# Transformer layer with delta-rule attention, forgetting attention and mixture of experts

A Trainium2 kernel in raw Bass, and a series of changes to it. Each change is traced through the code, then its result is given.

The kernel runs one layer in raw Bass, with a separate program for each engine inside one block. The sync engine streams weights into an eight-slot part of `ring`, and later loads expert weights into its 20 units. The tensor engine multiplies into eight PSUM banks, while the scalar and vector engines read the banks out, apply activations and masks, and write the operands for the next step. The expert phase walks 16 pairs of experts per round with 64 slots for each expert, gathers tokens by one-hot matmuls, and scatters weighted results into banks 0 to 3; further rounds run when an expert has more than 64 tokens. Named semaphores, counted up through the whole kernel, order the engines against each other and each engine against its own earlier instructions.

## The inputs

The reference program's inputs, by name, type and shape:

~~~text
x: float32 [1, 256, 1024]
c: float32 [1, 1024]
w_ada: float32 [1, 1024, 6144]
b_ada: float32 [1, 6144]
g_norm1: float32 [1, 1024]
w_in: float32 [1, 1024, 5644]
conv_w: float32 [1, 4, 1536]
a_log: float32 [1, 4]
dt_bias: float32 [1, 4]
g_onorm: float32 [1, 128]
b_fgate: float32 [1, 4]
w_o_delta: float32 [1, 512, 1024]
w_o_fox: float32 [1, 512, 1024]
w_out: float32 [1, 1024, 1024]
g_norm2: float32 [1, 1024]
w_router: float32 [1, 1024, 32]
b_router: float32 [1, 32]
w_gate_up: float32 [1, 32, 1024, 2048]
b_gate_up: float32 [1, 32, 2048]
w_down: float32 [1, 32, 1024, 1024]
b_down: float32 [1, 32, 1024]
g_final: float32 [1024]
~~~

## The kernel

This version passes the check below. Parts that the changes do not touch are left out, as marked.

~~~python
from contextlib import ExitStack
import concourse.bass as bass
from concourse import mybir
F32 = mybir.dt.float32
U32 = mybir.dt.uint32
ALU = mybir.AluOpType
ACT = mybir.ActivationFunctionType
AX = mybir.AxisListType
P = 128
BIG = 1e30
def mask_columns():
    kept = [("ident", P), ("iota_slot", 64), ("iota_expert", 32), ("rms_eps", 1), ("one", 1)]
    early = [("cum_chunk", P), ("suffix_chunk", P), ("cum_all", P), ("ones", P), ("before", P),
             ("outside_strict", P), ("outside_incl_t", P), ("fox_open", P), ("fox_outside", P)]
    early += [(f"level{s}", P) for s in range(6)]
    out = []
    for pack in (kept, early):
        at, d = 0, {}
        for name, w in pack:
            d[name] = (at, w)
            at += w
        out.append((d, at))
    return out
def layer_kernel(nc, x, c, w_ada, b_ada, g_norm1, w_in, conv_w, a_log, dt_bias, g_onorm, b_fgate,
                 w_o_delta, w_o_fox, w_out, g_norm2, w_router, b_router, w_gate_up, b_gate_up,
                 w_down, b_down, g_final, kept_masks, early_masks, out):
    T, D = x.shape[1], x.shape[2]
    KD = D // P
    TT = T // P
    HD = g_onorm.shape[1]
    H = a_log.shape[1]
    CH = 64
    NCH = T // CH
    E = w_router.shape[2]
    FF = w_down.shape[2]
    SLOTS = 64
    PAIRS = E // 2
    TOPK = 4
    SCALE = float(HD) ** -0.5
    LIMIT, ALPHA = 7.0, 1.702
    EPS = 1e-6
    UNIT = 2048
    NSTREAM = 8
    LEVELS = 6
    QKV = 3 * H * HD
    W = H * HD
    COL_Z = QKV
    COL_SMALL = COL_Z + W
    COL_FOX = COL_SMALL + 2 * H
    COL_F = COL_FOX + 3 * W
    COL_GATES = COL_F + H
    (KEPT, NKEPT), (EARLY, NEARLY) = mask_columns()
    with ExitStack() as ctx:
        ring = ctx.enter_context(nc.sbuf_tensor("ring", [P, 20, UNIT], F32))
        PERSIST = 12240
        kept = ctx.enter_context(nc.sbuf_tensor("kept", [P, PERSIST], F32))
        ps = ctx.enter_context(nc.psum_tensor("ps", [P, 8, 512], F32))
        sems = {}
        def S(name):
            if name not in sems:
                sems[name] = ctx.enter_context(nc.semaphore(name))
            return sems[name]
        flat = ring[:, :, :].rearrange("p u n -> p (u n)")
        def arena(at, n):
            return flat[:, NSTREAM * UNIT + at:NSTREAM * UNIT + at + n]
        def keep(at, n):
            return kept[:, at:at + n]
# ... lines 68 to 103 left out
        RAW = T + 3
# ... lines 105 to 114 left out
        attn_t = arena(21412, 1024).rearrange("p (t h n) -> p t h n", t=TT, h=H)
        tmp = arena(22436, 2048)
        Lm = arena(5120, 1024).rearrange("p (t h n) -> p t h n", t=TT, h=H)
        Mm = arena(6144, 1024).rearrange("p (t h n) -> p t h n", t=TT, h=H)
# ... lines 119 to 122 left out
        dec_a = arena(23460, 1024).rearrange("p (t h n) -> p t h n", t=TT, h=H)
        u_sb = dec_l
        w_t = dec_a
        state = Lm[:, 0]
        vnew = Mm
        o_sb = Rm
# ... lines 129 to 131 left out
        def km(name):
            a, w = KEPT[name]
            return masks_kept[:, a:a + w]
        def em(name, w=None):
            a, w0 = EARLY[name]
            return masks_early[:, a:a + (w or w0)]
        ident = km("ident")
        _at = [0]
        def sm(n):
            _at[0] += n
            assert _at[0] <= 400
            return small[:, _at[0] - n:_at[0]]
# ... lines 144 to 152 left out
        A1, A2 = sm(8), sm(8)
        fmax, fsum = sm(8).rearrange("p (t h) -> p t h", t=TT), sm(8).rearrange("p (t h) -> p t h", t=TT)
        oss = sm(8).rearrange("p (t h) -> p t h", t=TT)
        brout = sm(32)
# ... lines 157 to 165 left out
        BCVEC = {"c": 0, "b_ada": KD, "g1": 7 * KD, "g2": 8 * KD, "conv": 9 * KD, "go": 9 * KD + 48}
        vrows = tmp[:, 0:P]
        def vec(name, i=0, n=1):
            return vecs[:, BCVEC[name] + i:BCVEC[name] + i + n]
        def extra_rounds(eng, one_round):
            eng.wait_ge(S("rounds_ready"), 1)
            n = eng.value_load(rounds_u[0:1, 0:1], min_val=0, max_val=T // SLOTS - 1)
            with eng.If(n > 0):
                with eng.Fori(1, n + 1) as q:
                    one_round(q)
        def bank(b, a=0, n=512):
            return ps[:, b, a:a + n]
        win3 = w_in[0].rearrange("(k p) n -> p k n", p=P)
        def ada_unit(part, k):
            return w_ada[0, k * P:(k + 1) * P, part * UNIT:(part + 1) * UNIT], None
        def win_unit(col):
            return win3[:, :, col:col + 256], ("p (k n) -> p k n", dict(k=KD))
        def rows_unit(w, r0, kk):
            return (w[0, r0:r0 + kk * P, :].rearrange("(k p) n -> p k n", p=P), ("p (k n) -> p k n", dict(k=kk)))
        UNITS = [("ada0", k, ada_unit(0, k)) for k in range(KD)]
# ... lines 186 to 195 left out
        NUNITS = len(UNITS)
        UNIT_AT = {(name, i): n for n, (name, i, _) in enumerate(UNITS)}
        def unit_sb(n):
            return ring[:, n % NSTREAM, :]
        def unit_arrived(pe, name, i):
            n = UNIT_AT[(name, i)]
            pe.wait_ge(S(f"slot_in{n % NSTREAM}"), 16 * (n // NSTREAM + 1))
            return unit_sb(n)
        STREAMED = [16 * len(range(k, NUNITS, NSTREAM)) for k in range(NSTREAM)] + [0] * 12
        def expert_chunk_sem(u):
            return S(f"slot_in{u}")
        block = ctx.enter_context(nc.Block())
        @block.sync
        def _(sp):
            for n, (_, _, (src, view)) in enumerate(UNITS):
                if n >= NSTREAM:
                    sp.wait_ge(S("unit_used"), n - NSTREAM + 1)
                dst = unit_sb(n)
                if view:
                    dst = dst.rearrange(view[0], **view[1])
                sp.dma_start(dst, src).then_inc(S(f"slot_in{n % NSTREAM}"), 16)
            def load_gu(e, par, k):
                sp.dma_start(ring[:, par * KD + k, :], w_gate_up[0, e, k * P:(k + 1) * P, :]).then_inc(
                    expert_chunk_sem(par * KD + k), 16)
            def load_dn(e, j):
                sp.dma_start(ring[:, 16 + j, :].rearrange("p (k n) -> p k n", k=2),
                             w_down[0, e, j * 256:(j + 1) * 256, :].rearrange("(k p) n -> p k n", p=P)).then_inc(
                    expert_chunk_sem(16 + j), 16)
            assert UNIT_AT[("wo_delta", 0)] % NSTREAM == 6 and NUNITS % NSTREAM == 6
            sp.wait_ge(S("y_ps"), 8)
            for k in (6, 7, 0, 1):
                load_gu(0, 0, k)
            sp.wait_ge(S("out_ps"), 4)
            for k in (2, 3, 4, 5):
                load_gu(0, 0, k)
            sp.wait_ge(S("bdown_used"), 1)
            sp.wait_ge(S("top_exp"), 1)
            sp.wait_ge(S("gates_t_ready"), 1)
            for j in range(4):
                load_dn(0, j)
            for k in range(KD):
                load_gu(1, 1, k)
            for j in range(4):
                sp.wait_ge(S("dn_used"), j + 1)
                load_dn(1, j)
            def load_pair(I, i):
                for par in range(2):
                    for k in range(KD):
                        sp.wait_ge(S("gu_used"), I * 16 + (par * KD - 16 + k + 1))
                        load_gu(i * 2 + par, par, k)
                    for j in range(4):
                        sp.wait_ge(S("dn_used"), I * 8 + (par * 4 - 4 + j + 1))
                        load_dn(i * 2 + par, j)
            with sp.Fori(1, PAIRS) as i:
                load_pair(i, i)
            def one_round(q):
                I0 = q * PAIRS
                with sp.Fori(0, PAIRS) as i:
                    load_pair(I0 + i, i)
            extra_rounds(sp, one_round)
            sp.wait_ge(S("gt2b_ready"), 1)
            sp.dma_start(flat[:, 1024:2048], g_final.partition_broadcast(P)).then_inc(S("gfin_in"), 16)
        @block.tensor
        def _(pe):
            def mm(dst, lhsT, rhs, start, stop):
                return pe.matmul(dst, lhsT, rhs, start=start, stop=stop, skip_group_check=True)
# ... lines 262 to 269 left out
            def ada(part, b):
                for k in range(KD):
                    w = unit_arrived(pe, f"ada{part}", k)
                    for q in range(4):
                        last = mm(ps[32 * q:32 * q + 32, b, :], cb[:, k, :], w[:, 512 * q:512 * q + 512],
                                  k == 0, k == KD - 1)
                    last.then_inc(S("unit_used"), 1)
            def mod_transposes(part, b):
                pe.wait_ge(S("mod_rows_sb"), part + 1)
                for s in range(4):
                    last = pe.transpose(bank(b, s * P, P), mod_rows[:, s * P:(s + 1) * P], ident)
                last.then_inc(S("mod_cols_ps"), 1)
            def column_sums(b, sq_k, n, sem):
                for k in range(n):
                    last = mm(bank(b, 0, T), em("ones"), sq_k(k), k == 0, k == n - 1)
                last.then_inc(S(sem), 1)
            pe.wait_ge(S("cb_ready"), 1)
            ada(0, 4)
# ... lines 288 to 324 left out
            mm(bank(2, 328, 8), em("cum_all"), g8[:, 1, :], True, False)
            mm(bank(2, 328, 8), em("ones"), g8[:, 0, :], False, True).then_inc(S("cums_ps"), 1)
            pe.wait_ge(S("gb_ready"), 1)
            for h in range(H):
# ... lines 329 to 386 left out
            for s in range(1, LEVELS):
                pe.wait_ge(S("U_ready"), s)
                pe.wait_ge(S("M_ready"), s)
                for t in range(TT):
                    for h in range(H):
# ... lines 392 to 403 left out
            project("gates", LEVELS)
            pe.wait_ge(S("U_ready"), LEVELS)
            for t in range(TT):
                for h in range(H):
# ... lines 408 to 423 left out
            for n in range(NCH):
                t, r = n // 2, (n % 2) * CH
                rows = slice(r, r + CH)
                toks = slice(n * CH, (n + 1) * CH)
                pe.wait_ge(S("state_ready"), n + 1)
                for h in range(H):
                    last = mm(ps[rows, 2, h * P:(h + 1) * P], w_t[:, t, h, rows], state[:, h, :], True, True)
# ... lines 431 to 486 left out
            pe.wait_ge(S("xsq_ready"), 2)
            column_sums(2, lambda k: tmp.rearrange("p (k n) -> p k n", k=KD)[:, k, :], KD, "xss_ps")
            for t in range(TT):
                for k in range(KD):
# ... lines 491 to 509 left out
            pe.wait_ge(S("chosen_ready"), 1)
            chosen = tmp[:, 0:64].rearrange("p (t e) -> p t e", t=TT)
            mm(bank(7, 0, E), em("before"), chosen[:, 0, :], True, True)
            mm(bank(7, E, E), em("before"), chosen[:, 1, :], True, False)
            mm(bank(7, E, E), em("ones"), chosen[:, 0, :], False, True)
            mm(bank(7, 2 * E, E), em("ones"), chosen[:, 0, :], True, False)
            mm(bank(7, 2 * E, E), em("ones"), chosen[:, 1, :], False, True).then_inc(S("route_ps"), 1)
            pe.wait_ge(S("gate_w_ready"), 1)
            for t in range(TT):
# ... lines 519 to 522 left out
            for t in range(TT):
                for d in range(2):
                    last = mm(bank(2 * t + d), scat[:, t * P:(t + 1) * P], ypair[:, d * 512:(d + 1) * 512],
                              True, False)
            last.then_inc(S("bdown_used"), 1)
            def gather(n):
                pe.wait_ge(S("onehot_ready"), n)
                for half in range(2):
                    b = 7 - half
                    for kk in range(4):
                        k = 4 * half + kk
                        for t in range(TT):
                            last = mm(bank(b, kk * P, P), h2tok[:, t, k * P:(k + 1) * P], onehot[:, t, :],
                                      t == 0, t == TT - 1)
                    last.then_inc(S("xg_ps"), 1)
            def gate_up(i, par):
                e = i * 2 + par
                pe.wait_ge(S("sel_ready"), e + 1)
                pe.wait_ge(S("gate_ready"), e)
                pe.wait_ge(S("up_ready"), e)
                for q in range(4):
                    mm(ps[64 * (q % 2):64 * (q % 2) + 64, 4 + q // 2, :], sel[:, par, :],
                       bias_gu[:, 512 * q:512 * q + 512], True, False)
                for k in range(KD):
                    pe.wait_ge(expert_chunk_sem(par * KD + k), i * 16 + (16 + STREAMED[par * KD + k]))
                    for q in range(4):
                        last = mm(ps[64 * (q % 2):64 * (q % 2) + 64, 4 + q // 2, :], xg[:, k, par * 64:par * 64 + 64],
                                  ring[:, par * KD + k, 512 * q:512 * q + 512], False, k == KD - 1)
                    last.then_inc(S("gu_used"), 1)
            def act_transposes(i, par):
                pe.wait_ge(S("act_ready"), i * 2 + (par + 1))
                for j in range(4):
                    last = pe.transpose(bank(7, j * P, P), gate_a[:, j * P:(j + 1) * P], ident)
                last.then_inc(S("act_t_ps"), 1)
            def down(i, par):
                e = i * 2 + par
                pe.wait_ge(S("act_t_ready"), e + 1)
                for j in range(4):
                    pe.wait_ge(expert_chunk_sem(16 + j), i * 32 + (par * 16 + 16))
                    for kk in range(2):
                        k = 2 * j + kk
                        lhsT = act_t[:, (k % 4) * P + (k // 4) * 64:(k % 4) * P + (k // 4) * 64 + 64]
                        for d in range(2):
                            last = mm(ps[64 * d:64 * d + 64, 6, :], lhsT,
                                      ring[:, 16 + j, kk * 1024 + d * 512:kk * 1024 + d * 512 + 512],
                                      k == 0, k == KD - 1)
                    last.then_inc(S("dn_used"), 1)
            def scat_transposes():
                for t in range(TT):
                    last = pe.transpose(bank(7, t * P, P), gated[:, t, :], ident)
                last.then_inc(S("scat_ps"), 1)
            def scatter(stop=False):
                for t in range(TT):
                    for d in range(2):
                        last = mm(bank(2 * t + d), scat[:, t * P:(t + 1) * P], ypair[:, d * 512:(d + 1) * 512],
                                  False, stop)
                last.then_inc(S("scattered"), 1)
            pe.wait_ge(S("slots_taken"), 1)
            pe.wait_ge(S("h2tok_taken"), 2)
            pe.wait_ge(S("bias_in"), 16)
            def pair(i, first, more):
                gate_up(i, 0)
                if not first:
                    pe.wait_ge(S("y_moved"), i * 4)
                    scatter()
                act_transposes(i, 0)
                down(i, 0)
                pe.wait_ge(S("gated_ready"), i + 1)
                scat_transposes()
                gate_up(i, 1)
                if more:
                    pe.wait_ge(S("y_moved"), i * 4 + 2)
                    pe.wait_ge(S("scat_ready"), i + 1)
                    gather(i + 2)
                    pe.wait_ge(S("xg_ready"), i * 2 + 4)
                act_transposes(i, 1)
                if not more:
                    pe.wait_ge(S("y_moved"), i * 4 + 2)
                down(i, 1)
            def one_round(q):
                I0 = q * PAIRS
                gather(I0 + 1)
                pe.wait_ge(S("xg_ready"), I0 * 2 + 2)
                pair(I0, True, True)
                with pe.Fori(1, PAIRS - 1) as i:
                    pair(I0 + i, False, True)
                pair(I0 + (PAIRS - 1), False, False)
                pe.wait_ge(S("y_moved"), I0 * 4 + 4 * PAIRS)
                pe.wait_ge(S("scat_ready"), I0 + PAIRS)
                scatter(True)
            one_round(0)
            extra_rounds(pe, one_round)
            pe.wait_ge(S("gt2b_ready"), 1)
            for k in range(KD):
                last = mm(bank(4 + k // 4, (k % 4) * P, P), flat[:, k * P:(k + 1) * P], ident, True, True)
            last.then_inc(S("gt2_ps"), 1)
        @block.scalar
        def _(act):
            chain = [0]
            def link(ins):
                chain[0] += 1
                ins.then_inc(S("act_chain"), 1)
                act.wait_ge(S("act_chain"), chain[0])
            A = act.activation
            act.dma_start(masks_kept, kept_masks).then_inc(S("small_in"), 16)
            act.dma_start(vrows[0:8, :], c[0].rearrange("(k p) -> k p", p=P)).then_inc(S("small_in"), 16)
# ... lines 629 to 643 left out
            act.wait_ge(S("vecs_t"), 1)
            A(tmp, xTf, ACT.Square).then_inc(S("xsq_ready"), 1)
            act.wait_ge(S("xss_ps"), 1)
            link(A(rstd, bank(5, 0, T), ACT.Ln, scale=1.0 / D, bias=km("rms_eps")))
# ... lines 648 to 666 left out
            def silu_qkv(u):
                act.wait_ge(S("conv_ready"), u + 1)
                return A(qkv[:, 2 * u:2 * u + 2, :], qkv[:, 2 * u:2 * u + 2, :], ACT.Silu)
# ... lines 670 to 687 left out
            for half in range(2):
                A(tmp[:, half * 1024:(half + 1) * 1024],
                  qkv[:, 4 * half:4 * half + 4, :].rearrange("p h n -> p (h n)"), ACT.Square).then_inc(
                    S("qk_sq_ready"), 1)
            take("fqk", 2)
# ... lines 693 to 696 left out
            for half in range(2):
                act.wait_ge(S("qk_ss_ps"), half + 1)
                dst = tmp[:, half * 1024:(half + 1) * 1024]
                link(A(dst[:, 0:512], bank(2), ACT.Ln, bias=km("rms_eps")))
                A(dst[:, 512:1024], bank(7), ACT.Ln, bias=km("rms_eps")).then_inc(S("qk_ss_taken"), 1)
# ... lines 702 to 712 left out
            take("gates", 0)
            for s in range(1, LEVELS):
                act.wait_ge(S("R_ps"), s)
                A(Rm[:, 0], bank(2).rearrange("p (h n) -> p h n", h=H), ACT.Copy)
                A(Rm[:, 1], bank(7).rearrange("p (h n) -> p h n", h=H), ACT.Copy).then_inc(S("R_ready"), 1)
                take("gates", s)
            take("gates", LEVELS)
            act.wait_ge(S("uw_ps"), 1)
            A(u_sb[:, 0], bank(2).rearrange("p (h n) -> p h n", h=H), ACT.Copy)
            A(u_sb[:, 1], bank(7).rearrange("p (h n) -> p h n", h=H), ACT.Copy).then_inc(S("uw_taken"), 1)
            act.wait_ge(S("uw_ps"), 2)
            A(w_t, ps[:, 3:5, :].rearrange("p t (h n) -> p t h n", h=H), ACT.Copy).then_inc(S("uw_taken"), 1)
            take("gates", LEVELS + 1)
            for t in range(TT):
                act.wait_ge(S("fox_max_ready"), t + 1)
                for h in range(H):
                    p = (fox_p0, fox_p1)[t][:, h, :]
                    last = A(p, p, ACT.Exp, bias=fmax[:, t, h:h + 1], accum_out=fsum[:, t, h:h + 1])
                last.then_inc(S("fox_exp"), 1)
            act.wait_ge(S("fox_ps"), 2)
            act.wait_ge(S("fox_s_taken"), 1)
            A(fox_pt0[:, 0:2, :], ps[:, 6, :].rearrange("p (h n) -> p h n", h=2), ACT.Copy)
            A(fox_pt0[:, 2:4, :], ps[:, 0, :].rearrange("p (h n) -> p h n", h=2), ACT.Copy).then_inc(
                S("fox_pt_ready"), 1)
            A(fox_pt1, bank(5).rearrange("p (h n) -> p h n", h=H), ACT.Copy).then_inc(S("fox_pt_ready"), 1)
            act.wait_ge(S("fox_ps"), 3)
            A(obT[:, 0:2, :], ps[:, 1, :].rearrange("p (h n) -> p h n", h=2), ACT.Copy)
            A(obT[:, 2:4, :], ps[:, 5, :].rearrange("p (h n) -> p h n", h=2), ACT.Copy).then_inc(S("obT_ready"), 1)
            for t in range(TT):
                act.wait_ge(S("o_ps"), t + 1)
                for h in range(H):
                    last = A(u_sb[:, t, h, :], bank(3 + t, h * P, P), ACT.Square,
                             accum_out=oss[:, t, h:h + 1])
            link(last)
            link(A(oss, oss, ACT.Ln, scale=1.0 / HD, bias=km("rms_eps")))
            A(oss, oss, ACT.Exp, scale=-0.5).then_inc(S("oss_ready"), 1)
            act.dma_start(wrout, w_router[0].rearrange("(k p) e -> p k e", p=P)).then_inc(S("wrout_in"), 16)
            act.wait_ge(S("x1_ready"), 1)
            A(tmp, xTf, ACT.Square).then_inc(S("xsq_ready"), 1)
            act.wait_ge(S("xss_ps"), 2)
            rs2 = tmp[:, 0:T]
            link(A(rs2, bank(2, 0, T), ACT.Ln, scale=1.0 / D, bias=km("rms_eps")))
            A(rs2, rs2, ACT.Exp, scale=-0.5).then_inc(S("rstd_ready"), 1)
# ... lines 756 to 769 left out
                    S("h2tok_taken"), 1)
            act.wait_ge(S("top_ready"), 1)
            for t in range(TT):
                last = A(top8[:, t, 0:TOPK], top8[:, t, 0:TOPK], ACT.Exp, bias=ssum[:, t:t + 1],
                         accum_out=ssum[:, 2 + t:3 + t])
            last.then_inc(S("top_exp"), 1)
            def take_xg(n):
                act.wait_ge(S("xg_ps"), n)
                A(xg[:, 0:4, :], bank(7).rearrange("p (k n) -> p k n", k=4), ACT.Copy).then_inc(S("xg_ready"), 1)
            def expert(i, par, more):
                e = i * 2 + par
                act.wait_ge(S("gate_ready"), e + 1)
                A(sig_a, gate_a, ACT.Sigmoid, scale=ALPHA).then_inc(S("sig_ready"), 1)
                if par == 1 and more:
                    take_xg(i * 2 + 3)
                act.wait_ge(S("act_t_ps"), e + 1)
                A(act_t, bank(7), ACT.Copy).then_inc(S("act_t_ready"), 1)
                act.wait_ge(S("dn_used"), e * 4 + 4)
                if par == 0:
                    act.wait_ge(S("scattered"), i)
                A(ypair[par * 64:par * 64 + 64, 0:512], ps[0:64, 6, :], ACT.Copy).then_inc(S("y_moved"), 1)
            act.wait_ge(S("bdown_used"), 1)
            def one_round(q):
                I0 = q * PAIRS
                take_xg(I0 * 2 + 1)
                with act.Fori(0, PAIRS - 1) as i:
                    for par in range(2):
                        expert(I0 + i, par, True)
                for par in range(2):
                    expert(I0 + (PAIRS - 1), par, False)
            one_round(0)
            extra_rounds(act, one_round)
            for t in range(TT):
                act.wait_ge(S("x2_ready"), t + 1)
                link(A(oss[:, 1, t:t + 1], oss[:, 0, t:t + 1], ACT.Ln, scale=1.0 / D, bias=km("rms_eps")))
                A(oss[:, 1, t:t + 1], oss[:, 1, t:t + 1], ACT.Exp, scale=-0.5).then_inc(S("rstd_ready"), 1)
            for t in range(TT):
                act.wait_ge(S("out_sb"), t + 1)
                act.dma_start(out[0, t * P:(t + 1) * P, :], flat[:, 2048 + t * D:2048 + (t + 1) * D]).then_inc(
                    S("out_done"), 16)
            act.wait_ge(S("out_done"), 16 * TT)
        @block.vector
        def _(dve):
            chain = [0]
            def link(ins):
                chain[0] += 1
                ins.then_inc(S("dve_chain"), 1)
                dve.wait_ge(S("dve_chain"), chain[0])
            TTn, TS, STT, CP = dve.tensor_tensor, dve.tensor_scalar, dve.scalar_tensor_tensor, dve.tensor_copy
            xTf = xT.rearrange("p k n -> p (k n)")
            dve.wait_ge(S("vecs_t"), 1)
            link(CP(vecs, bank(7, 0, 121)))
            CP(cb, vecs[:, 0:KD].unsqueeze(2).to_broadcast([P, KD, 32])).then_inc(S("cb_ready"), 1)
            dve.wait_ge(S("x_t"), 2)
            CP(xTf[:, 0:1024].rearrange("p (b n) -> p b n", b=2), ps[:, 0:2, :]).then_inc(S("xT_half"), 1)
            dve.wait_ge(S("xsq_ready"), 1)
            dve.wait_ge(S("rstd_ready"), 1)
            link(TTn(hT, xT, rstd.unsqueeze(1).to_broadcast([P, KD, T]), ALU.mult))
            S_mod = [0]
            def take_mod(part, b):
                dve.wait_ge(S("mod_cols_ps"), part + 1)
                m = mod[:, 16 * part:16 * part + 16].rearrange("p (i s) -> p i s", i=4)
                src = bank(b).rearrange("p (s i r) -> p i s r", s=4, i=4)[:, :, :, 0]
                bb = vec("b_ada", 16 * part, 16).rearrange("p (i s) -> p i s", i=4)
                ins = TTn(m, src, bb, ALU.add)
                ins.then_inc(S("mod_cols_taken"), 1)
                dve.wait_ge(S("mod_cols_taken"), part + 1)
            def take_mod_rows(part, b):
                dve.wait_ge(S("unit_used"), UNIT_AT[(f"ada{part}", KD - 1)] + 1)
                CP(mod_rows, bank(b)).then_inc(S("mod_rows_sb"), 1)
            take_mod_rows(0, 4)
            take_mod(0, 6)
# ... lines 842 to 861 left out
            dve.wait_ge(S("small_ps"), 2)
            ins = CP(s12, bank(2, 256, 24).rearrange("p (t c) -> p t c", t=TT))
            ins.then_inc(S("s12_ready"), 1)
            dve.wait_ge(S("s12_ready"), 1)
# ... lines 866 to 883 left out
            dve.wait_ge(S("g8_ready"), 1)
            CP(gb, g8.unsqueeze(3).to_broadcast([P, TT, 2 * H, P])).then_inc(S("gb_ready"), 1)
            dve.wait_ge(S("cums_ps"), 1)
            ins = CP(cums.rearrange("p a t h -> p (a t h)"), bank(2, 288, 48))
            ins.then_inc(S("cums_taken"), 1)
            dve.wait_ge(S("cums_taken"), 1)
            for half in range(2):
                dve.wait_ge(S("qk_rstd"), half + 1)
                v = qkv[:, 4 * half:4 * half + 4, :].rearrange("p h n -> p (h n)")
                r = tmp[:, half * 1024:(half + 1) * 1024]
                if half == 0:
                    STT(v, v, SCALE, r, ALU.mult, ALU.mult).then_inc(S("unit_qk"), 1)
# ... lines 896 to 919 left out
            def per_head(dst, b, f):
                return TTn(dst, bank(b).rearrange("p (h n) -> p h n", h=H), f.unsqueeze(2).to_broadcast([P, H, P]),
                           ALU.mult)
# ... lines 923 to 938 left out
            def level(s):
                for t in range(TT):
                    last = TTn(Mm[:, t], Lm[:, t], em(f"level{s}").unsqueeze(1).to_broadcast([P, H, P]), ALU.mult)
                return last
# ... lines 943 to 946 left out
            dve.wait_ge(S("X1_ready"), 1)
            level(1).then_inc(S("M_ready"), 1)
            dve.wait_ge(S("pairs_ps"), 2)
            for t in range(TT):
# ... lines 951 to 955 left out
            dve.wait_ge(S("U1_ps"), 1)
            CP(Um[:, 0], bank(2).rearrange("p (h n) -> p h n", h=H))
            CP(Um[:, 1], bank(7).rearrange("p (h n) -> p h n", h=H)).then_inc(S("U_ready"), 1)
            for s in range(1, LEVELS):
                dve.wait_ge(S("XMX_ps"), s)
                if s < LEVELS - 1:
                    TTn(Xm, Xm, ps[:, 3:5, :].rearrange("p t (h n) -> p t h n", h=H), ALU.subtract)
                TTn(Um, Um, ps[:, 5:7, :].rearrange("p t (h n) -> p t h n", h=H), ALU.subtract).then_inc(
                    S("U_ready"), 1)
                dve.wait_ge(S("U_ready"), s + 1)
                if s < LEVELS - 1:
                    level(s + 1).then_inc(S("M_ready"), 1)
            dve.wait_ge(S("M_ready"), LEVELS - 1)
            dve.memset(state, 0.0).then_inc(S("state_ready"), 1)
            dve.wait_ge(S("fox_ps"), 1)
            STT(fox_p0, bank(5).rearrange("p (h n) -> p h n", h=H), SCALE, fox_e0, ALU.mult, ALU.subtract)
            for j, b in enumerate((6, 0)):
                last = STT(fox_p1[:, 2 * j:2 * j + 2, :], bank(b).rearrange("p (h n) -> p h n", h=2), SCALE,
                           fox_e1[:, 2 * j:2 * j + 2, :], ALU.mult, ALU.subtract)
            last.then_inc(S("fox_s_taken"), 1)
            dve.wait_ge(S("fox_s_taken"), 1)
            dve.tensor_reduce(fmax[:, 0, :], fox_p0, AX.X, ALU.max)
            link(dve.tensor_reduce(fmax[:, 1, :], fox_p1, AX.X, ALU.max))
            TS(fmax, fmax, -1.0, None, ALU.mult).then_inc(S("fox_max_ready"), 2)
            dve.wait_ge(S("uw_taken"), 1)
            for n in range(NCH):
                t, r = n // 2, (n % 2) * CH
                rows = slice(r, r + CH)
                dve.wait_ge(S("ws_ps"), n + 1)
                TTn(vnew[rows, t], u_sb[rows, t], ps[rows, 2, :].rearrange("p (h n) -> p h n", h=H),
                    ALU.subtract).then_inc(S("vnew_ready"), 1)
                if n < NCH - 1:
                    dve.wait_ge(S("ds_ps"), n + 1)
                    for h in range(H):
                        last = STT(state[:, h, :], state[:, h, :], eg[:, h, n:n + 1], bank(7, h * P, P),
                                   ALU.mult, ALU.add)
                    last.then_inc(S("state_ready"), 1)
                    dve.wait_ge(S("state_ready"), n + 2)
                if n == 0:
                    dve.wait_ge(S("fox_exp"), 2)
                    link(dve.reciprocal(fsum, fsum))
                    TTn(fox_p0, fox_p0, fsum[:, 0, :].unsqueeze(2).to_broadcast([P, H, P]), ALU.mult)
                    TTn(fox_p1, fox_p1, fsum[:, 1, :].unsqueeze(2).to_broadcast([P, H, T]), ALU.mult).then_inc(
                        S("fox_p_ready"), 1)
            dve.wait_ge(S("oss_ready"), 1)
            for t in range(TT):
                last = per_head(o_sb[:, t], 3 + t, oss[:, t, :])
# ... lines 1003 to 1030 left out
            dve.wait_ge(S("rstd_ready"), 2)
            ins = TTn(merged, xT, tmp[:, 0:T].unsqueeze(1).to_broadcast([P, KD, T]), ALU.mult)
            ins.then_inc(S("h2_scaled"), 1)
            dve.wait_ge(S("h2_scaled"), 1)
# ... lines 1035 to 1039 left out
            idx_u = arena(128, 16).bitcast(U32).rearrange("p (t j) -> p t j", t=TT)
            chosen = tmp[:, 0:64].rearrange("p (t e) -> p t e", t=TT)
            dve.wait_ge(S("logits_ps"), 2)
            link(TTn(lg, bank(2, 256, 64).rearrange("p (t e) -> p t e", t=TT),
                     brout.unsqueeze(1).to_broadcast([P, TT, E]), ALU.add))
            for t in range(TT):
                link(dve.max(top8[:, t, :], lg[:, t, :]))
                link(dve.max_index(idx_u[:, t, :], top8[:, t, :], lg[:, t, :]))
            CP(idx8, idx_u)
            TS(ssum[:, 0:2], top8[:, :, 0], -1.0, None, ALU.mult).then_inc(S("top_ready"), 1)
            dve.memset(gate_w, 0.0)
# ... lines 1051 to 1076 left out
            link(TS(posm, posm, -1.0, None, ALU.add))
            CP(counts, bank(7, 64, E)).then_inc(S("slots_taken"), 1)
            dve.wait_ge(S("slots_taken"), 1)
            link(dve.tensor_reduce(rounds_part, counts, AX.X, ALU.max))
            link(TS(rounds_f, rounds_part, SLOTS + 0.5, None, ALU.is_ge))
            for n in range(2, T // SLOTS):
                link(STT(rounds_f, rounds_part, n * SLOTS + 0.5, rounds_f, ALU.is_ge, ALU.add))
            CP(rounds_u, rounds_f).then_inc(S("rounds_ready"), 1)
            dve.wait_ge(S("route_ps"), 2)
            ins = CP(scat[0:E, :], ps[0:E, 4, 0:T])
            ins.then_inc(S("gates_t_ready"), 1)
            def build(dst, i, weigh):
                for par in range(2):
                    for t in range(TT):
                        col = i * 2 + par
                        d = dst[:, t, par * SLOTS:(par + 1) * SLOTS]
                        if weigh:
                            last = TS(d, km("iota_slot"), posm[:, t, bass.ds(col, 1)], gate_w[:, t, bass.ds(col, 1)],
                                      ALU.is_equal, ALU.mult)
                        else:
                            last = TS(d, km("iota_slot"), posm[:, t, bass.ds(col, 1)], None, ALU.is_equal)
                return last
            def select(e, par):
                return CP(sel[:, par, :], ident[:, bass.ds(e, 1)].to_broadcast([P, SLOTS]))
            def take_xg(n):
                dve.wait_ge(S("xg_ps"), n)
                CP(xg[:, 4:8, :], bank(6).rearrange("p (k n) -> p k n", k=4)).then_inc(S("xg_ready"), 1)
            def expert(I, i, par, more):
                e = I * 2 + par
                dve.wait_ge(S("gu_used"), e * 8 + 8)
                dve.wait_ge(S("act_t_ps"), e)
                TS(gate_a, bank(4), LIMIT, None, ALU.min).then_inc(S("gate_ready"), 1)
                TS(up_a, bank(5), LIMIT, -LIMIT, ALU.min, ALU.max).then_inc(S("up_ready"), 1)
                dve.wait_ge(S("gate_ready"), e + 1)
                dve.wait_ge(S("up_ready"), e + 1)
                STT(up_a, up_a, 1.0, gate_a, ALU.add, ALU.mult).then_inc(S("up_done"), 1)
                dve.wait_ge(S("up_done"), e + 1)
                dve.wait_ge(S("sig_ready"), e + 1)
                TTn(gate_a, up_a, sig_a, ALU.mult).then_inc(S("act_ready"), 1)
                if more:
                    select(i * 2 + (par + 2), par).then_inc(S("sel_ready"), 1)
                if par == 1 and more:
                    take_xg(I * 2 + 4)
                if par == 0 and more:
                    dve.wait_ge(S("xg_ps"), I * 2 + 2)
                    build(onehot, i + 1, False).then_inc(S("onehot_ready"), 1)
                dve.wait_ge(S("dn_used"), e * 4 + 4)
                if par == 0:
                    dve.wait_ge(S("scattered"), I)
                CP(ypair[par * 64:par * 64 + 64, 512:1024], ps[64:128, 6, :]).then_inc(S("y_moved"), 1)
                if par == 0:
                    dve.wait_ge(S("scat_ps"), I + 1)
                    CP(scat, bank(7, 0, T)).then_inc(S("scat_ready"), 1)
                    if more:
                        build(gated, i + 1, True).then_inc(S("gated_ready"), 1)
            def one_round(q):
                I0 = q * PAIRS
                build(onehot, 0, False).then_inc(S("onehot_ready"), 1)
                for par in range(2):
                    select(par, par).then_inc(S("sel_ready"), 1)
                build(gated, 0, True).then_inc(S("gated_ready"), 1)
                take_xg(I0 * 2 + 2)
                with dve.Fori(0, PAIRS - 1) as i:
                    for par in range(2):
                        expert(I0 + i, i, par, True)
                for par in range(2):
                    expert(I0 + (PAIRS - 1), PAIRS - 1, par, False)
            def later_round(q):
                dve.wait_ge(S("scattered"), q * PAIRS)
                TS(posm, posm, -float(SLOTS), None, ALU.add).then_inc(S("posm_moved"), 1)
                dve.wait_ge(S("posm_moved"), q)
                one_round(q)
            one_round(0)
            extra_rounds(dve, later_round)
            CP(flat[:, 0:1024].rearrange("p (k n) -> p k n", k=KD),
               mod[:, 40:48].unsqueeze(2).to_broadcast([P, KD, P])).then_inc(S("gt2b_ready"), 1)
            gt2_row = flat[:, 4096:5120]
            x2 = flat[:, 2048:4096].rearrange("p (t d) -> p t d", t=TT)
            dve.wait_ge(S("gt2_ps"), 1)
            link(CP(gt2_row.rearrange("p (b n) -> p b n", b=2), ps[:, 4:6, :]))
            dve.wait_ge(S("gfin_in"), 16)
            for t in range(TT):
# ... lines 1159 to 1168 left out
        def _(pool):
            pool.memset(raw[:, :, 0:3], 0.0).then_inc(S("zeroed"), 1)
            pool.wait_ge(S("proj_taken"), 22)
            pool.memset(bias_gu, 0.0).then_inc(S("zeroed"), 1)
            pool.wait_ge(S("h2_scaled"), 1)
            pool.wait_ge(S("x1tok_ps"), TT)
            pool.memset(ypair, 0.0).then_inc(S("zeroed"), 1)
            pool.wait_ge(S("zeroed"), 2)
            pool.dma_start(bias_gu[0:E, :], b_gate_up[0]).then_inc(S("bias_in"), 16)
            pool.wait_ge(S("zeroed"), 3)
            pool.dma_start(ypair[0:E, :], b_down[0]).then_inc(S("bdown_in"), 16)
_INS = ["x", "c", "w_ada", "b_ada", "g_norm1", "w_in", "conv_w", "a_log", "dt_bias", "g_onorm", "b_fgate",
        "w_o_delta", "w_o_fox", "w_out", "g_norm2", "w_router", "b_router", "w_gate_up", "b_gate_up",
        "w_down", "b_down", "g_final"]
def constant_masks():
    import numpy as np
    r = np.arange(P)[:, None]
    q = np.arange(P)[None, :]
# ... lines 1187 to 1204 left out
def kernel(**inputs):
    import numpy as _np
    import concourse.bacc as _bacc
    from concourse import mybir as _mybir
    from concourse.bass_utils import run_bass_kernel_spmd as _run
    nc = _bacc.Bacc("TRN2", target_bir_lowering=False, num_devices=1)
    arrays, args = {}, []
    values = [(n, inputs[n]) for n in _INS]
    values += list(zip(("kept_masks", "early_masks"), constant_masks()))
    for name, value in values:
        a = _np.ascontiguousarray(value)
        arrays[f"in_{name}_dram"] = a
        args.append(nc.dram_tensor(f"in_{name}_dram", a.shape, _mybir.dt.from_np(a.dtype), kind="ExternalInput").ap())
    shape = inputs["x"].shape
    args.append(nc.dram_tensor("out_0_dram", shape, _mybir.dt.float32, kind="ExternalOutput").ap())
# ... lines 1220 to 1223 left out
~~~

## The check

Each version is built for the chip and then run in the instruction-level simulator with its race detector on. The run must end, and the outputs must be finite and agree with the reference within bounds. A version can fail by a data race (a PSUM bank conflict among them), a semaphore race, a deadlock, NaN or inf, wrong values, a read of memory that it has not written, or a refusal by the build. The simulator fills memory that was never written with NaN and refuses most reads of bytes that still belong to an earlier tile.

## Change 1, to the kernel above

~~~diff
--- before.py
+++ after.py
@@ -173,6 +173,9 @@
             with eng.If(n > 0):
                 with eng.Fori(1, n + 1) as q:
                     one_round(q)
+        def wait_past_first(eng, sem, count):
+            if not (isinstance(count, int) and count == 0):
+                eng.wait_ge(sem, count)
         def bank(b, a=0, n=512):
             return ps[:, b, a:a + n]
         win3 = w_in[0].rearrange("(k p) n -> p k n", p=P)
@@ -538,8 +541,8 @@
             def gate_up(i, par):
                 e = i * 2 + par
                 pe.wait_ge(S("sel_ready"), e + 1)
-                pe.wait_ge(S("gate_ready"), e)
-                pe.wait_ge(S("up_ready"), e)
+                wait_past_first(pe, S("gate_ready"), e)
+                wait_past_first(pe, S("up_ready"), e)
                 for q in range(4):
                     mm(ps[64 * (q % 2):64 * (q % 2) + 64, 4 + q // 2, :], sel[:, par, :],
                        bias_gu[:, 512 * q:512 * q + 512], True, False)
@@ -786,13 +789,15 @@
                 A(act_t, bank(7), ACT.Copy).then_inc(S("act_t_ready"), 1)
                 act.wait_ge(S("dn_used"), e * 4 + 4)
                 if par == 0:
-                    act.wait_ge(S("scattered"), i)
+                    wait_past_first(act, S("scattered"), i)
                 A(ypair[par * 64:par * 64 + 64, 0:512], ps[0:64, 6, :], ACT.Copy).then_inc(S("y_moved"), 1)
             act.wait_ge(S("bdown_used"), 1)
             def one_round(q):
                 I0 = q * PAIRS
                 take_xg(I0 * 2 + 1)
-                with act.Fori(0, PAIRS - 1) as i:
+                for par in range(2):
+                    expert(I0, par, True)
+                with act.Fori(1, PAIRS - 1) as i:
                     for par in range(2):
                         expert(I0 + i, par, True)
                 for par in range(2):
@@ -1104,7 +1109,7 @@
             def expert(I, i, par, more):
                 e = I * 2 + par
                 dve.wait_ge(S("gu_used"), e * 8 + 8)
-                dve.wait_ge(S("act_t_ps"), e)
+                wait_past_first(dve, S("act_t_ps"), e)
                 TS(gate_a, bank(4), LIMIT, None, ALU.min).then_inc(S("gate_ready"), 1)
                 TS(up_a, bank(5), LIMIT, -LIMIT, ALU.min, ALU.max).then_inc(S("up_ready"), 1)
                 dve.wait_ge(S("gate_ready"), e + 1)
@@ -1122,7 +1127,7 @@
                     build(onehot, i + 1, False).then_inc(S("onehot_ready"), 1)
                 dve.wait_ge(S("dn_used"), e * 4 + 4)
                 if par == 0:
-                    dve.wait_ge(S("scattered"), I)
+                    wait_past_first(dve, S("scattered"), I)
                 CP(ypair[par * 64:par * 64 + 64, 512:1024], ps[64:128, 6, :]).then_inc(S("y_moved"), 1)
                 if par == 0:
                     dve.wait_ge(S("scat_ps"), I + 1)
@@ -1136,7 +1141,9 @@
                     select(par, par).then_inc(S("sel_ready"), 1)
                 build(gated, 0, True).then_inc(S("gated_ready"), 1)
                 take_xg(I0 * 2 + 2)
-                with dve.Fori(0, PAIRS - 1) as i:
+                for par in range(2):
+                    expert(I0, 0, par, True)
+                with dve.Fori(1, PAIRS - 1) as i:
                     for par in range(2):
                         expert(I0 + i, i, par, True)
                 for par in range(2):
~~~

The change adds `wait_past_first`, which omits a wait whose count is the Python integer 0, uses it at five waits, and peels the first pair out of the scalar and vector engines' `Fori` loops. Two things are to be checked: whether every omitted wait is one that a count of 0 already satisfies, and whether the peeled calls and shortened loops run each pair once with unchanged semaphore counts.

The five waits carry the counts `e`, `e`, `i`, `e` and `I`. In `one_round(0)`, `I0 = q * PAIRS` is the Python integer 0. The helper therefore drops both waits of the first `gate_up`, the scalar engine's `scattered` wait, and the vector engine's `act_t_ps` and `scattered` waits for expert 0. A semaphore is never below 0, so none of these held anything back. For `par` 1, `e` is 1 and the wait is issued. With a `Fori` value in the count, it is no Python integer and `eng.wait_ge(sem, count)` runs.

The earlier `Fori(0, PAIRS - 1)` made 15 trips and one last pair followed, 16 in all. Now pair 0 stands alone, `Fori(1, PAIRS - 1)` makes 14 trips, and the last pair follows: 1 + 14 + 1 = 16. The peeled `expert(I0, 0, par, True)` uses trip 0's indices: it selects experts 2 and 3 and builds one-hot 1. Each call posts the same increments in the same order, so every awaited count still belongs to the same expert.

Verdict: it passes the check.

Result: the version passed the check.

## Change 2, to the kernel above

~~~diff
--- before.py
+++ after.py
@@ -535,11 +535,12 @@
                             last = mm(bank(b, kk * P, P), h2tok[:, t, k * P:(k + 1) * P], onehot[:, t, :],
                                       t == 0, t == TT - 1)
                     last.then_inc(S("xg_ps"), 1)
-            def gate_up(i, par):
+            def gate_up(i, par, first):
                 e = i * 2 + par
                 pe.wait_ge(S("sel_ready"), e + 1)
-                pe.wait_ge(S("gate_ready"), e)
-                pe.wait_ge(S("up_ready"), e)
+                if not (first and par == 0):
+                    pe.wait_ge(S("gate_ready"), e)
+                    pe.wait_ge(S("up_ready"), e)
                 for q in range(4):
                     mm(ps[64 * (q % 2):64 * (q % 2) + 64, 4 + q // 2, :], sel[:, par, :],
                        bias_gu[:, 512 * q:512 * q + 512], True, False)
@@ -579,9 +580,11 @@
                 last.then_inc(S("scattered"), 1)
             pe.wait_ge(S("slots_taken"), 1)
             pe.wait_ge(S("h2tok_taken"), 2)
+            gather(1)
+            pe.wait_ge(S("xg_ready"), 2)
             pe.wait_ge(S("bias_in"), 16)
             def pair(i, first, more):
-                gate_up(i, 0)
+                gate_up(i, 0, first)
                 if not first:
                     pe.wait_ge(S("y_moved"), i * 4)
                     scatter()
@@ -589,7 +592,7 @@
                 down(i, 0)
                 pe.wait_ge(S("gated_ready"), i + 1)
                 scat_transposes()
-                gate_up(i, 1)
+                gate_up(i, 1, first)
                 if more:
                     pe.wait_ge(S("y_moved"), i * 4 + 2)
                     pe.wait_ge(S("scat_ready"), i + 1)
~~~

The change adds `gather(1)` and a wait on `xg_ready` ahead of `pair`, and lets `gate_up` skip its `gate_ready` and `up_ready` waits for a round's first expert. Two things are to be checked: whether banks 4 and 5 are free when `gate_up` skips those waits in any round, and whether the `xg_ps` counts that both `take_xg` functions await still match the gathers issued.

The skipped waits ask for `e`. In round 0 that is 0, which orders nothing. In a later round q it is 32q, but the preceding `act_transposes` has waited for `act_ready` at 32q. The vector engine posts that after its own waits on `gate_ready` and `up_ready`, so its reads of banks 4 and 5 are over. This place holds.

`gather` posts `xg_ps` once for bank 7 and once for bank 6. The added `gather(1)` brings the count to 2, and `one_round(0)` still calls `gather(I0 + 1)`, which brings it to 4. In pair 0 with `par` 1, the scalar engine calls `take_xg(i * 2 + 3)` and waits for 3, a count met before `gather(2)` begins.

Its other guard, `gate_ready` at 2, covers the tensor engine only through `gate_up(0, 1)`, directly before `gather(2)`. The copy from `bank(7)` is unordered against the matmuls writing bank 7. The vector engine's `take_xg(4)` is early on bank 6 too, but stands behind `sig_ready` and a multiply.

Verdict: it fails with a data race.

Result: the version failed with a data race.

~~~text
PsumBankConflict: PSUM bank conflict (core 0): Activation READ(ps) and the earlier PE WRITE(ps) both use PSUM bank 7, partitions 0-31, and nothing orders them: the earlier instruction is PE instruction #1105 and engine Activation is only synchronized with PE instructions through #1097. Two engines may not access one 2048-byte PSUM bank within the same 32-partition quadrant at the same time, reads included and whether or not their bytes overlap (here partitions 0-127 on PE and 0-127 on Activation): the bank is one single-ported RAM per partition and the hardware does not arbitrate. On trn2 the NEFF runs to completion and NRT reports TRAINIUM_NC_ERROR_TYPE_PSUM_COLLISION (NRT_EXEC_COMPLETED_WITH_ERR, code 1004), a colliding read can return corrupted data and a colliding Activation or DVE write is mostly dropped; measured for every pairing of a PE write, an Activation read or write and a DVE read or write in one block, clean across quadrants and across banks. Order the two with a semaphore wait, or put them on different banks. (neuron-cc's scheduler fences such pairs, in a pass concourse does not run; Tile serializes the accesses to each PSUM bank.)
[cut]
~~~

## Change 3, to the kernel above

~~~diff
--- before.py
+++ after.py
@@ -535,11 +535,12 @@
                             last = mm(bank(b, kk * P, P), h2tok[:, t, k * P:(k + 1) * P], onehot[:, t, :],
                                       t == 0, t == TT - 1)
                     last.then_inc(S("xg_ps"), 1)
-            def gate_up(i, par):
+            def gate_up(i, par, first):
                 e = i * 2 + par
                 pe.wait_ge(S("sel_ready"), e + 1)
-                pe.wait_ge(S("gate_ready"), e)
-                pe.wait_ge(S("up_ready"), e)
+                if not (first and par == 0):
+                    pe.wait_ge(S("gate_ready"), e)
+                    pe.wait_ge(S("up_ready"), e)
                 for q in range(4):
                     mm(ps[64 * (q % 2):64 * (q % 2) + 64, 4 + q // 2, :], sel[:, par, :],
                        bias_gu[:, 512 * q:512 * q + 512], True, False)
@@ -579,9 +580,11 @@
                 last.then_inc(S("scattered"), 1)
             pe.wait_ge(S("slots_taken"), 1)
             pe.wait_ge(S("h2tok_taken"), 2)
+            gather(1)
+            pe.wait_ge(S("xg_ready"), 2)
             pe.wait_ge(S("bias_in"), 16)
             def pair(i, first, more):
-                gate_up(i, 0)
+                gate_up(i, 0, first)
                 if not first:
                     pe.wait_ge(S("y_moved"), i * 4)
                     scatter()
@@ -589,7 +592,7 @@
                 down(i, 0)
                 pe.wait_ge(S("gated_ready"), i + 1)
                 scat_transposes()
-                gate_up(i, 1)
+                gate_up(i, 1, first)
                 if more:
                     pe.wait_ge(S("y_moved"), i * 4 + 2)
                     pe.wait_ge(S("scat_ready"), i + 1)
@@ -599,19 +602,10 @@
                 if not more:
                     pe.wait_ge(S("y_moved"), i * 4 + 2)
                 down(i, 1)
-            def one_round(q):
-                I0 = q * PAIRS
-                gather(I0 + 1)
-                pe.wait_ge(S("xg_ready"), I0 * 2 + 2)
-                pair(I0, True, True)
-                with pe.Fori(1, PAIRS - 1) as i:
-                    pair(I0 + i, False, True)
-                pair(I0 + (PAIRS - 1), False, False)
-                pe.wait_ge(S("y_moved"), I0 * 4 + 4 * PAIRS)
-                pe.wait_ge(S("scat_ready"), I0 + PAIRS)
-                scatter(True)
-            one_round(0)
-            extra_rounds(pe, one_round)
+            pair(0, True, True)
+            with pe.Fori(1, PAIRS - 1) as i:
+                pair(i, False, True)
+            pair(PAIRS - 1, False, False)
             pe.wait_ge(S("gt2b_ready"), 1)
             for k in range(KD):
                 last = mm(bank(4 + k // 4, (k % 4) * P, P), flat[:, k * P:(k + 1) * P], ident, True, True)
~~~

The change moves the first `gather` ahead of `pair`, skips two waits in the first `gate_up`, and replaces the tensor engine's `one_round` and `extra_rounds` with straight calls of `pair`. Two things are to be checked: whether the last pair's `ypair` rows are still scattered into banks 0 to 3, and whether the tensor engine still serves every round the other engines run.

`pair` with `first` False waits for `y_moved` at `i * 4` and scatters the pair before it; `pair(0, True, True)` scatters nothing. `Fori(1, PAIRS - 1)` makes 14 trips and `pair(PAIRS - 1, False, False)` adds one: 15 scatters, for pairs 0 to 14. Pair 15 was scattered by `scatter(True)` in the removed `one_round`, after `y_moved` at 64 and `scat_ready` at 16. The other engines still fill `ypair` and `scat` for experts 30 and 31, but the tensor engine goes on to `gt2b_ready`. The vector `expert` asks for `scattered` at 15, which is met, so the pairs finish without that term.

The sync, scalar and vector engines still call `extra_rounds`. With an expert above 64 tokens, `later_round` would wait for `scattered` at 16 while only 15 are posted. That second fault needs an overfull expert; the missing scatter needs none and comes at the end of the first round.

The moved `gather(1)` still posts `xg_ps` twice, and the skipped waits had count 0. Banks 0 to 3 lack experts 30 and 31 for every token routed to them.

Verdict: it gives wrong values.

Result: the version gave wrong values.

~~~text
output 0 (1, 256, 1024): relative error 1.961e-01 (under 2e-2 is asked for); farthest at (0, 5, 821): -17.305618286132812 for 42.527000427246094
~~~
